# A change to a kernel

A Trainium2 kernel in raw Bass. Each change is traced through the code before it is run; then its result is given, and at the end why.

## The inputs

From the reference program:

~~~python
D_MODEL = 1024
BATCH = 1
SEQ = 256
DEPTH = 2
N_A_LAYERS = DEPTH // 2
N_B_LAYERS = DEPTH - N_A_LAYERS
MIX_W = D_MODEL
MEM_LEN = 256
MEM_HEADS = 4
MEM_HEAD_DIM = 64
MEM_W = MEM_HEADS * MEM_HEAD_DIM
SEQ_MIX_W = MIX_W - MEM_W
HGRN_EXPAND = 128
HGRN_HEADS = SEQ_MIX_W // HGRN_EXPAND
HGRN_DK = HGRN_EXPAND
HGRN_DV = SEQ_MIX_W // HGRN_HEADS
HGRN_CHUNK = 64
SB_HEAD_DIM = 64
SB_HEADS = SEQ_MIX_W // SB_HEAD_DIM
SB_BLOCK = 128
A_IN_W = 4 * SEQ_MIX_W + MEM_W
B_IN_W = SEQ_MIX_W + MEM_W
N_GROUPS = 4
EXPERTS_PER_GROUP = 4
N_EXPERTS = N_GROUPS * EXPERTS_PER_GROUP
TOP_K_IN_GROUP = 2
D_EXPERT = 256
DEEPNORM_ALPHA = (2 * DEPTH) ** 0.25
DEEPNORM_BETA = (8 * DEPTH) ** -0.25
LN_EPS = 1e-5
RMS_EPS = 1e-6
DEPTH_2 = 1
N_MIXERS = 2
N_ATTN_LAYERS = (DEPTH_2 + N_MIXERS - 1) // N_MIXERS
N_SSM_LAYERS = DEPTH_2 // N_MIXERS
ATTN_HEAD_DIM = 64
ATTN_HEADS = D_MODEL // ATTN_HEAD_DIM
Q_BLOCK = 128
SSM_EXPAND = 2
SSM_D_INNER = SSM_EXPAND * D_MODEL
SSM_HEAD_DIM = 64
def setup_inputs(seed=0):
    out = dict(first_inputs(seed))
    for name, value in second_inputs(seed + 1).items():
        if name != "x":
            out[name + "_2"] = value
    return out
def setup_inputs(seed=0):
    import zlib
    import numpy as np
    out = dict(_drawn_inputs(seed))
    spreads = {}
    factors = {'mem': 3.185,
     'a_gnorm': 8.0,
     'w_mem_kv': 3.141,
     'b_group': 8.0,
     'b_router': 8.0,
     'ln_mix_b_2': 2.844,
     'ffn_conv_b_2': 8.0,
     'ln_ffn_b_2': 2.956,
     'ple_b_gate_2': 24.108}
    for name, (base, spread) in spreads.items():
        noise = np.random.default_rng([zlib.crc32(name.encode()), seed]).standard_normal(out[name].shape)
        drawn = base * np.exp(spread * noise) if base else spread * noise
        out[name] = __import__('jax').numpy.asarray(drawn.astype(out[name].dtype))
    for name, factor in factors.items():
        out[name] = (out[name] * factor).astype(out[name].dtype)
    return out
~~~

## The kernel

This version passes the check below. Parts that the changes do not touch are left out, as marked.

~~~python
import math
from contextlib import ExitStack
import concourse.bass as bass
from concourse import mybir
F32 = mybir.dt.float32
F32R = mybir.dt.float32r
I32 = mybir.dt.int32
I8 = mybir.dt.int8
ALU = mybir.AluOpType
ACT = mybir.ActivationFunctionType
AX = mybir.AxisListType.X
P = 128
D = 1024
T = 256
TB = T // P
KC = D // P
# ... lines 17 to 21 left out
GROUPS = 4
PER_GROUP = 4
EXPERTS = GROUPS * PER_GROUP
PAIRS = EXPERTS // 2
SLOTS = 64
# ... lines 27 to 41 left out
_sizes = [("A_Q", 3), ("A_F", 3), ("A_IG", 6), ("A_QM", 1), ("MK0", 1), ("MV0", 1),
          ("MV1", 1), ("O0", 4), ("MK1", 1), ("E0", 0), ("B_V", 3), ("B_KQ", 7),
# ... lines 44 to 52 left out
STREAM = []
for _p in range(PAIRS):
    STREAM += [("G", 2 * _p + _e, _half) for _half in range(2) for _e in range(2)]
# ... lines 56 to 62 stand in the diff
GU_AT = [STREAM.index(("G", 2 * _p, 0)) for _p in range(PAIRS)]
DN_AT = [STREAM.index(("D", 2 * _p, 0)) for _p in range(PAIRS)]
def fills(h):
# ... lines 66 to 81 left out
    for layer in range(2):
# ... lines 83 to 102 left out
for _j, _w in enumerate("aaa"):
# ... lines 104 to 110 left out
_unit("MK1", AT["MK1"], 1, [7], "a")
_unit("B_V0", AT["B_V"], 2, [0, 2], "av")
_unit("B_V1", AT["B_V"] + 2, 1, [1], "v")
for _j, _name in enumerate(("B_K0", "B_Q0", "B_QM", "B_K1", "B_Q1", "B_K2", "B_Q2")):
# ... lines 115 to 124 left out
def drained_by(name, who):
    upto = _order[:_order.index(name) + 1]
    return sum(who in UNITS[u][3] for u in upto)
def free_waits(name):
    i = _order.index(name)
    last = {}
# ... lines 131 to 134 left out
class Tally:
    def __init__(self, eng, sem):
        self.eng, self.sem, self.n, self.dyn = eng, sem, 0, None
# ... lines 138 to 141 left out
    def settle(self, but=0):
        n = self.n - but
        self.eng.wait_ge(self.sem, n if self.dyn is None else self.dyn + n)
# ... lines 145 to 148 left out
        self.dyn, self.at, self.per = i * per, self.n, per
# ... lines 150 to 152 left out
def build(nc, a, out, FAST_LIMIT=SLOTS):
    ctx = ExitStack()
    with ctx:
        starts = {}
        def sb(name, shape, dt=F32):
            starts[name] = (nc.sbuf_base + 31) // 32 * 32
            return ctx.enter_context(nc.sbuf_tensor(name, shape, dt))
        def over(name, of, shape, dt=F32, at=0):
            return nc.alloc_sbuf_tensor_at(name, shape, dt, offset=starts[of] + 4 * at)
        sems = {}
        def sem(name):
            if name not in sems:
                sems[name] = ctx.enter_context(nc.semaphore(name))
            return sems[name]
# ... lines 167 to 170 left out
        xt = sb("xt", [P, 2, KC, T], F32R)
        xt_hi, xt_lo = xt[:, 0, :, :], xt[:, 1, :, :]
        mixed = sb("mixed", [P, TB, D])
        gain = sb("gain", [P, 2, D])
        mt_hi = sb("mt_hi", [P, KC, T], F32R)
        mt_lo = sb("mt_lo", [P, KC, T], F32R)
        perm = sb("perm", [P, TB, 2 * P], F32R)
        perm_t = sb("perm_t", [P, 2, T], F32R)
        ht_hi = sb("ht_hi", [P, 2, 2, T], F32R)
        ht_lo = sb("ht_lo", [P, 2, 2, T], F32R)
        mem_k = sb("mem_k", [P, 2, 2, T])
        mem_v = sb("mem_v", [P, 2, TB, MEM_W])
        ident = sb("ident", [P, P])
        ident_r = sb("ident_r", [P, P], F32R)
# ... lines 185 to 187 left out
        before = sb("before", [P, P])
# ... lines 189 to 192 left out
        slot_no = sb("slot_no", [P, P])
# ... lines 194 to 197 left out
        r_w = sb("r_w", [P, 2, KC, 20])
        ln_fm = sb("ln_fm", [P, 2, 2, KC])
# ... lines 200 to 202 left out
        f_w = sb("f_w", [P, KC, 2, 16], F32R)
# ... lines 204 to 216 left out
        slot_gate = sb("slot_gate", [P, 2, 2])
        arena = sb("arena", [P, 9216])
        hi_as_raw = over("hi_as_raw", "w_hi", [P, RING, HALF])
# ... lines 220 to 225 stand in the diff
        def ar(at, *dims):
            n = 1
            for d in dims:
# ... lines 229 to 237 left out
        x_plain = ar(0, KC, P)
        small_w = ar(7680, 3, 160)
        r_beta = ar(8192, 2, KC, 20)
        r_part = ar(8512, 2, 4, 20)
        x_hi, x_lo = (t[:].rearrange("p (b k) t -> p b (k t)", b=TB) for t in (xt_hi, xt_lo))
        xt_raw = ar(0, KC, T)
# ... lines 244 to 257 left out
        drained_a, drained_v = sem("drained_a"), sem("drained_v")
# ... lines 259 to 272 left out
        perms = [perm, perm_t]
        slots_t = ht_lo
        def slots_of(p):
            return slots_t[:, p // 2 % 2, p % 2, :] if p < PAIRS - 1 else perm[:, 0, :]
# ... lines 277 to 429 left out
        r_at = rt[:, 202:234].rearrange("p (b e) -> p b e", b=2)
# ... lines 431 to 524 left out
        c_rows = perm[:].rearrange("p b t -> p (b t)")[:, 0:384]
# ... lines 526 to 552 left out
        MOE_SEMS = ("perm_ready", "turned_perm", "perm_out", "gathered", "xg_out", "y_sum", "y_hi", "y_lo",
                    "slot_gates", "gates_out", "again_turned", "again_out")
        silu_ready, h_ready, h_turned, ht_ready = (sem(n) for n in ("silu_ready", "h_ready", "h_turned", "ht_ready"))
        def gu_used(p):
            return GU_AT[p] + 4
        def gu_bank(p):
# ... lines 559 to 564 stand in the diff
            at = 4 * ((j + 1) % 2) + 2 * q
            return psum[:, at:at + 2, :]
        def again(b):
# ... lines 568 to 570 left out
        def small_parts(part):
            return [(f_w[:, :, part, :], small_w[:, 2, 0:128].rearrange("p (k e) -> p k e", k=KC))]
        @block.tensor
        def _(pe):
            def mm(o, l, r, start, stop, skip=False):
                return pe.matmul(o, l, r, start=start, stop=stop, skip_group_check=skip)
            def free(name):
                for u in free_waits(name):
                    for who, s in (("a", drained_a), ("v", drained_v)):
                        if who in UNITS[u][3]:
                            pe.wait_ge(s, drained_by(u, who))
# ... lines 582 to 591 left out
            def fm_products(h, bank, xh, xl, after=nothing):
                wh, wl = (w_half(h, w).rearrange("p (k n) -> p k n", k=8) for w in (w_hi, w_lo))
                for n, (c, k) in enumerate([(c, k) for c in range(2) for k in range(KC)]):
                    ws = slice(P * c, P * c + P)
                    for i, (x, w) in enumerate(passes(xh[:, k, :], xl[:, k, :], wh[:, k, ws], wl[:, k, ws])):
                        last = mm(psum[:, bank, T * c:T * c + T], w, x, n == 0 and i == 0,
                                  n == 2 * KC - 1 and i == 2, skip=True)
                    if n == 2 * KC - 1:
                        last.then_inc(half_used, 1)
                    after((n + 1) / (2 * KC))
            def first_half(name, after=nothing):
# ... lines 603 to 605 left out
                for part in range(2):
                    for x, ready, w, (split, n) in (
# ... lines 608 to 612 left out
                        for c in range(2):
                            for k in range(4 * part, 4 * part + 4):
                                begins = part == 0 and w is wh and x is xt_hi and (c, k) == (0, 0)
                                ends = part == 1 and w is wl and (c, k) == (1, KC - 1)
                                last = mm(psum[:, bank, T * c:T * c + T], w[:, k, P * c:P * c + P], x[:, k, :],
                                          begins, ends, skip=True)
                            after(part, w is wh and x is xt_hi, c)
# ... lines 620 to 624 left out
            def tm256_block(name, b, xh, xl, after=nothing, ks=range(KC)):
# ... lines 626 to 628 left out
                for k in ks:
                    ts = slice(P * b, P * b + P)
                    for i, (x, w) in enumerate(passes(xh[:, k, ts], xl[:, k, ts], wh[:, k, :], wl[:, k, :])):
                        last = mm(psum[:, banks[0], 256 * b:256 * b + 256], x, w,
                                  b == 0 and k == 0 and i == 0, b == 1 and k == KC - 1 and i == 2, skip=True)
# ... lines 634 to 648 left out
            def tm_block(h, half, b, bank, xh, xl, fresh=True):
# ... lines 650 to 652 left out
                for kk in range(4):
                    k = 4 * half + kk
                    for i, (x, w) in enumerate(passes(xh[:, k, ts], xl[:, k, ts], wh[:, kk, :], wl[:, kk, :])):
                        last = mm(psum[:, bank, :], x, w, fresh and k == 0 and i == 0, k == KC - 1 and i == 2,
                                  skip=True)
# ... lines 658 to 662 left out
            def mark(banks):
                for bank in banks:
                    mm(psum[:, bank, :], zeros_r[:], zeros_r[:].rearrange("p (o n) -> p o n", o=1)
                       .to_broadcast([P, 4, P]), True, True, skip=True).then_inc(sem("marked"), 1)
# ... lines 667 to 734 left out
            def a_step(st):
# ... lines 736 to 738 left out
                else:
                    pe.wait_ge(drained_a, drained_by(f"A_Q{p}", "a"))
# ... lines 741 to 798 left out
            pe.wait_ge(drained_a, drained_by("MK0", "a"))
# ... lines 800 to 802 left out
            pe.wait_ge(drained_a, drained_by("MV0", "a"))
# ... lines 804 to 874 left out
            def raw_logits(layer, b):
                for k in range(KC):
                    if k % 4 == 0:
                        pe.wait_ge(sem("raw_out"), 4 * layer + 2 * b + k // 4 + 1)
                    last = mm(psum[:, 4 + b, 0:20], xt_raw[:, k, P * b:P * b + P], r_w[:, layer, k, :],
                              k == 0, k == KC - 1)
                last.then_inc(sem("raw_logits"), 1)
            def logits_of(w, n, b, bank):
                for k in range(KC):
                    for i, x in enumerate((xt_hi, xt_lo)):
                        last = mm(psum[0:2 * n, bank, P * b:P * b + P], w[:, k, :, :].rearrange("p a e -> p (a e)"),
                                  x[:, k, P * b:P * b + P], k == 0 and i == 0, k == KC - 1 and i == 1)
# ... lines 887 to 894 left out
            def experts(layer):
                s = {n: sem(f"{n}{layer}") for n in MOE_SEMS}
                base = AT[f"E{layer}"]
                zeros_row = zeros_r[:].rearrange("p (o n) -> p o n", o=1).to_broadcast([P, 4, P])
# ... lines 899 to 914 left out
                if layer == 0:
                    fm_half("MK1", mt_hi, mt_lo, between)
# ... lines 917 to 925 left out
                def gather_block(g, r, bank, b):
                    for k in range(2 * r, 2 * r + 2):
                        for x in (x_hi, x_lo):
                            last = mm(psum[:, bank, T * (k % 2):T * (k % 2) + T], x[:, b, P * k:P * k + P],
                                      perms[g % 2][:, b, :], b == 0 and k % 2 == 0 and x is x_hi,
                                      b == 1 and k % 2 == 1 and x is x_lo, skip=True)
                    if b:
                        last.then_inc(s["gathered"], 1)
                def gather_piece(g, r, bank):
# ... lines 935 to 940 stand in the diff
                def turn_perm(p):
                    for b in range(TB):
                        last = mm(psum[:, 5, T + P * b:T + P * b + P],
                                  perms[p // 2 % 2][:, b, P * (p % 2):P * (p % 2) + P], ident_r[:], True, True)
                    last.then_inc(s["turned_perm"], 1)
                def gates_of(g):
                    if g == 0:
                        pe.wait_ge(sem("gated"), layer + 1)
                    for q in range(2):
                        for e in range(2):
                            j = 2 * q + e
                            for b in range(TB):
                                last = mm(psum[SLOTS * e:SLOTS * e + SLOTS, 5, q:q + 1],
                                          perms[g % 2][:, b, SLOTS * j:SLOTS * j + SLOTS].bitcast(F32),
                                          r_gate[:, b, 4 * g + j:4 * g + j + 1], b == 0, b == 1, skip=True)
                    last.then_inc(s["slot_gates"], 1)
                def scatter_block(p, c, y, b):
                    last = mm(psum[:, 2 * b + c, :], slots_of(p)[:, P * b:P * b + P], y[:, c, :],
                              False, p == PAIRS - 1 and y is y_of(p)[1], skip=True)
# ... lines 960 to 985 left out
                    turn_part(turn_set, norm_no, 0, 1)
                def weights_in(n):
                    pe.wait_ge(slab_sem(layer, n), landed_at(layer, n))
# ... lines 989 to 996 stand in the diff
                        for e in range(2):
                            weights_in(n + e)
                        w = [slab(layer, n + e).rearrange("p (k n) -> p k n", k=4) for e in range(2)]
# ... lines 1000 to 1006 stand in the diff
                                          xs[:, k, SLOTS * j:SLOTS * j + SLOTS], w[e][:, kk, :],
                                          k == 0, k == KC - 1, skip=True)
                                if layer == 0 and (p, k, e) == (0, 0, 0):
# ... lines 1010 to 1013 left out
                def turn_h(p):
                    pe.wait_ge(h_ready, pair_of(layer, p + 1))
# ... lines 1016 to 1018 left out
                def down(p, cs=range(2)):
                    n = DN_AT[p]
                    pe.wait_ge(ht_ready, pair_of(layer, p + 1))
# ... lines 1022 to 1024 left out
                    for c in cs:
                        for f in range(2):
                            for e in range(2):
                                last = mm(psum[SLOTS * e:SLOTS * e + SLOTS, Y_BANK[c], :],
                                          ht[:, p % 2, f, SLOTS * e:SLOTS * e + SLOTS],
                                          w[e][:, f, 512 * c:512 * c + 512], f == 0, f == 1, skip=True)
# ... lines 1031 to 1034 left out
                def hooks(p):
                    g = p // 2
                    def after(k):
                        if k != 2:
                            return
                        if p == 0 and layer == 0:
                            pe.wait_ge(drained_a, drained_by("MK1", "a"))
                        if p == 1:
                            pe.wait_ge(s["perm_out"], 1)
# ... lines 1044 to 1054 stand in the diff
                            pe.wait_ge(s["perm_out"], p + 1)
                            turn_h(p - 1)
                        if p > 1 and g < GROUPS - 1:
                            gather_two(p)
                    return after
                def short_path():
                    for p in range(PAIRS):
# ... lines 1062 to 1069 stand in the diff
                    turn_h(PAIRS - 1)
                    down(PAIRS - 2, (1,))
                    for c in range(2):
# ... lines 1073 to 1075 left out
                def dense_path():
                    xd = x_slots[0]
                    def down_all(p):
                        n = DN_AT[p]
                        pe.wait_ge(ht_ready, pair_of(layer, p + 1))
                        for e in range(2):
                            weights_in(n + e)
                            w = slab(layer, n + e).rearrange("p (k n) -> p k n", k=2)
                            for c in range(2):
                                for b in range(TB):
                                    for f in range(2):
                                        last = mm(psum[:, 2 * b + c, :], ht[:, e, f, P * b:P * b + P],
                                                  w[:, f, 512 * c:512 * c + 512], False, False, skip=True)
                        last.then_inc(slab_used, 2)
                    pe.wait_ge(s["xg_out"], 4)
                    if layer == 0:
                        pe.wait_ge(drained_a, drained_by("MK1", "a"))
                    for b in range(TB):
                        for k in range(KC):
# ... lines 1095 to 1099 left out
                    for p in range(PAIRS):
                        if p:
                            pe.wait_ge(ht_ready, pair_of(layer, p))
                        for half in range(2):
                            for e in range(2):
# ... lines 1105 to 1107 left out
                                for b in range(TB):
                                    for kk in range(4):
                                        k = 4 * half + kk
                                        last = mm(psum[:, 4 + 2 * e + b, :], xd[:, k, P * b:P * b + P], w[:, kk, :],
                                                  k == 0, k == KC - 1)
# ... lines 1113 to 1115 left out
                        pe.wait_ge(h_ready, pair_of(layer, p + 1))
# ... lines 1117 to 1123 left out
                    for b in range(TB):
                        for c in range(2):
                            mm(psum[:, 2 * b + c, :], zeros_r[:], zeros_row, False, True, skip=True)\
# ... lines 1127 to 1137 stand in the diff
                    short_path()
            pe.wait_ge(small_l, 1)
            pe.wait_ge(sem("both_ready"), 1)
# ... lines 1141 to 1158 left out
            def scores(u):
                kind, p = B_UNITS[u]
                if u in B_NEEDS:
                    pe.wait_ge(drained_v, drained_by(B_NEEDS[u], "v"))
# ... lines 1163 to 1174 left out
                for hh in range(2):
                    mm(o[hh][:, 0:T], b_k[rows[hh], p, 0:P], b_q[rows[hh], p, :], True, False, skip=True)
                for hh in range(2):
                    mm(o[hh][:, T:T + P], b_k[rows[hh], p, P:T], b_q[rows[hh], p, P:T], False, False, skip=True)
                for hh in range(2):
                    last = mm(two_blocks(o[hh]), ident_r[:], twice(bias_sb_r), False, True, skip=True)
# ... lines 1181 to 1183 left out
            def twice(v):
                return v[:].rearrange("p (o t) -> p o t", o=1).to_broadcast([P, 2, P])
            def middle(u):
# ... lines 1187 to 1192 left out
                for hh in range(2):
                    o, sp = psum[:, slot(u) + hh, :], b_s[:, p % 2, hh, :]
                    mm(o[:, 0:384], neg_from[:], sp[:, 0:384], False, False, skip=True)
                    last = mm(o[:, P:T], neg_ones[:], sp[:, T:384], False, True, skip=True)
                last.then_inc(sem("sb_log"), 1)
            def product(u):
                kind, p = B_UNITS[u]
                if kind == "M":
                    pe.wait_ge(sem("mem_pt"), 4 + 2 * p + 2)
                    for m in range(2):
                        for hh in range(2):
                            h = 2 * p + hh
                            last = mm(psum[64 * hh:64 * hh + 64, slot(u), 0:T], mem_v[:, 1, m, 64 * h:64 * h + 64],
                                      mem_work(1, h)[:, m, :], m == 0, m == 1, skip=True)
# ... lines 1207 to 1263 left out
            def fox_scores(p):
                if p % 2 == 0:
                    pe.wait_ge(drained_a, drained_by(f"C_Q{p // 2}", "a"))
                    pe.wait_ge(drained_v, drained_by(f"C_K{p // 2}", "v"))
# ... lines 1268 to 1275 left out
                for hh in range(2):
                    h = 2 * p + hh
                    mm(o[hh][:, 0:384], c_pick[:, h:h + 1].to_broadcast([P, P]), c_rows,
                       False, False, skip=True)
# ... lines 1280 to 1347 left out
            def up_pair(j, h, i=None):
                for q in range(2):
                    pe.wait_ge(lo_split, h + q + 1 if i is None else i * 4 + (h + q + 1))
# ... lines 1351 to 1372 left out
            def gate_tile(n, after=nothing):
# ... lines 1374 to 1376 left out
                for k in range(KC):
# ... lines 1378 to 1383 left out
                    for i, (x, w) in enumerate(passes(xt_hi[:, k, ts], xt_lo[:, k, ts], wh, wl)):
                        last = mm(o, x, w, k == 0 and i == 0 and n < len(GATE_TILES) - 1, k == KC - 1 and i == 2,
                                  skip=True)
# ... lines 1387 to 1402 left out
        def _(act):
            own = Tally(act, sem("act_own"))
            done = [0]
            def fn(o, i, f, **kw):
                return act.activation(o, i, f, **kw)
            limit = [AT["E0"]]
            def round_to(upto):
                while done[0] < min(upto, limit[0]):
# ... lines 1411 to 1416 left out
                    fn(w_half(h, w_hi), w_half(h, raw), ACT.Copy).then_inc(hi_split, 1)
# ... lines 1418 to 1427 left out
            def split_block(s, b):
                for c in range(2):
                    act.wait_ge(tr_done, s + 2 * b + c + 1)
                    fn(of_block(xt_hi, b)[:, c, :, :], turned(b)[:, c, :, :], ACT.Copy).then_inc(tr_hi, 1)
            def copy_unit(name, dst, bank, scale=1.0, f=ACT.Copy):
                used(UNITS[name][0] + UNITS[name][1] - 1)
                fn(dst, psum[:, bank, 0:dst.free_size()], f, scale=scale).then_inc(drained_a, 1)
# ... lines 1435 to 1440 left out
            for h in range(3):
# ... lines 1442 to 1444 left out
                fn(w_hi[:, h, 0:HALF // 2], raw[:, h, 0:HALF // 2], ACT.Copy).then_inc(sem("first_hi"), 1)
# ... lines 1446 to 1448 left out
                fn(w_hi[:, h, HALF // 2:], raw[:, h, HALF // 2:], ACT.Copy).then_inc(hi_split, 1)
# ... lines 1450 to 1454 left out
            act.dma_start(f_bias[:], a["attn_b_f_2"].to_broadcast([P, 16])).then_inc(small_in, 16)
            act.dma_start(conv[:], a["conv"]).then_inc(small_in, 16)
            act.dma_start(ln_fm[:], a["ln_fm"]).then_inc(small_in, 16)
            act.dma_start(gain[:, 0, 0:SEQ_W], a["a_gnorm"].to_broadcast([P, SEQ_W])).then_inc(rows_in, 16)
# ... lines 1459 to 1492 left out
            def a_drain(name):
                if name == "A_IG0":
# ... lines 1495 to 1497 left out
                    last.then_inc(drained_a, 1)
                elif name == "A_IG1":
# ... lines 1500 to 1505 left out
                    last.then_inc(drained_a, 1)
                elif name == "A_IG2":
# ... lines 1508 to 1510 left out
                    last.then_inc(drained_a, 1)
# ... lines 1512 to 1517 left out
            for n, h in enumerate(A_HALVES):
# ... lines 1519 to 1532 left out
            def mem_pt(layer, h, bank):
                act.wait_ge(sem("mem_turned"), 4 * layer + h + 1)
                fn(mem_work(layer, h).rearrange("p m t -> p (m t)"), psum[:, bank, :], ACT.Copy)\
# ... lines 1536 to 1548 left out
            def expert_gains(layer):
                for i, v in enumerate((a["ln_ffn_g"], a["ln_ffn_b"])):
                    act.dma_start(ffn_gain[:, i, :], v[layer].rearrange("(o d) -> o d", o=1).to_broadcast([P, D]))\
                        .then_inc(sem("ffn_gain_in"), 16)
            def experts(layer):
                base = AT[f"E{layer}"]
                s = {n: sem(f"{n}{layer}") for n in MOE_SEMS}
                def raw_sum(b):
                    for c in range(2):
                        act.wait_ge(sem("sum_seen"), 4 * layer + 2 * b + c + 1)
                        fn(x_res[:, b, 512 * c:512 * c + 512], psum[:, 2 * b + c, :], ACT.Copy)\
                            .then_inc(sem("sum_ready"), 1)
                def raw_out(b):
                    for c in range(2):
                        act.wait_ge(sem("raw_turned"), 4 * layer + 2 * b + c + 1)
                        fn(xt_raw[:, 4 * c:4 * c + 4, P * b:P * b + P], turned(b)[:, c, :, :], ACT.Copy)\
                            .then_inc(sem("raw_out"), 1)
                def round_x(b):
                    act.wait_ge(ln_done, 8 * layer + 2 * b + 2)
                    act.wait_ge(half_used, AT[f"O{layer}"] + 4)
                    fn(x_hi[:, b, :], x_res[:, b, :], ACT.Copy).then_inc(sem("x_rounded"), 1)
# ... lines 1570 to 1575 left out
                round_x(1)
                if layer == 0:
                    copy_unit("MK1", mem_k[:, 1, :, :].rearrange("p c t -> p (c t)"), 7)
# ... lines 1579 to 1585 stand in the diff
                    act.wait_ge(slab_used, len(STREAM) * layer + gu_used(p))
                    if p >= 2:
                        act.wait_ge(h_ready, pair_of(layer, p - 1))
                    fn(ex_s[:, p % 2, 0, :], psum[:, gu_bank(p), 0:256], ACT.Silu).then_inc(silu_ready, 1)
                def take_h(p):
                    act.wait_ge(h_turned, pair_of(layer, p + 1))
                    if p >= 2:
                        act.wait_ge(slab_used, len(STREAM) * layer + dn_used(p - 2))
                    fn(ht[:, p % 2, :, 0:P], psum[:, 5, 0:2 * P].rearrange("p (f t) -> p f t", f=2), ACT.Copy)\
                        .then_inc(ht_ready, 1)
                def round_y(p, cs=range(2)):
                    for c in cs:
# ... lines 1598 to 1601 left out
                        fn(y_of(p)[0][:, c, :], psum[:, Y_BANK[c], :], ACT.Copy).then_inc(s["y_hi"], 1)
                def short_path():
                    for p in range(PAIRS):
# ... lines 1605 to 1611 stand in the diff
                        if 0 < p < PAIRS - 1:
                            round_y(p - 1)
                    round_y(PAIRS - 2, (0,))
# ... lines 1615 to 1618 left out
                def dense_path():
                    for b in range(TB):
                        act.wait_ge(s["again_turned"], b + 1)
                        for c in range(2):
                            last = fn(x_slots[0][:, 4 * c:4 * c + 4, P * b:P * b + P], again(b)[:, c, :, :], ACT.Copy)
                        last.then_inc(s["again_out"], 1)
                    for p in range(PAIRS):
                        act.wait_ge(slab_used, len(STREAM) * layer + gu_used(p))
                        if p:
                            act.wait_ge(h_ready, pair_of(layer, p))
# ... lines 1629 to 1632 left out
                        act.wait_ge(h_turned, pair_of(layer, p + 1))
                        if p:
                            act.wait_ge(slab_used, len(STREAM) * layer + dn_used(p - 1))
                        for e in range(2):
# ... lines 1637 to 1644 stand in the diff
                act.wait_ge(s["xg_out"], 4)
                for b in range(TB):
                    fn(psum[:, 2 * b:2 * b + 2, :], x_res[:, b, :].rearrange("p (c n) -> p c n", c=2), ACT.Copy)
# ... lines 1648 to 1654 left out
            fn(mem_v[:, 1, :, :].rearrange("p m c -> p (m c)"), psum[:, 3, :], ACT.Copy).then_inc(drained_a, 1)
# ... lines 1656 to 1658 left out
            act.wait_ge(drained_a, drained_by("MV1", "a"))
# ... lines 1660 to 1663 left out
            def split_first(s, base):
                for c in range(2):
                    act.wait_ge(tr_done, s + c + 1)
                    fn(x_plain[:, 4 * c:4 * c + 4, :], turned(0)[:, c, :, :], ACT.Copy).then_inc(sem("plain_in"), 1)
                for c in range(2):
                    act.wait_ge(sem("plain_in"), NATIVE.index(base) + c + 1)
                    fn(of_block(xt_hi, 0)[:, c, :, :], x_plain[:, 4 * c:4 * c + 4, :], ACT.Copy).then_inc(tr_hi, 1)
# ... lines 1671 to 1674 left out
            def split_other(s):
                for c in range(2):
                    act.wait_ge(tr_done, s + 2 + c + 1)
                    fn(of_block(xt_hi, 1)[:, c, :, :], turned(1)[:, c, :, :], ACT.Copy).then_inc(tr_hi, 1)
# ... lines 1679 to 1704 left out
            def out_high(at, u, chunk):
                act.wait_ge(sem("unit_out"), at + u + 1)
                fn(mt_hi[:, chunk, :], psum[:, slot(u), 0:T], ACT.Copy).then_inc(sem("unit_hi"), 1)
            for u in range(10):
# ... lines 1709 to 1714 left out
                if u == 5:
                    act.wait_ge(drained_v, drained_by("B_Q2", "v"))
# ... lines 1717 to 1725 left out
                if u == 4:
                    act.wait_ge(drained_v, drained_by("B_K2", "v"))
# ... lines 1728 to 1739 left out
            fn(ht_hi[:, 0, :, :].rearrange("p k t -> p (k t)"), psum[:, 7, :], ACT.Copy).then_inc(tr_hi, 1)
            act.wait_ge(sem("c_turned"), 1)
            fn(c_rows[:, 0:P], psum[:, 6, 0:P], ACT.Copy)
            fn(c_rows[:, P:384], psum[:, 6, 0:T], ACT.Copy).then_inc(sem("c_split"), 1)
# ... lines 1744 to 1755 left out
            def fox_pt(p):
# ... lines 1757 to 1759 left out
                fn(c_pt[:, p % 2, :, :], psum[:, slot(p):slot(p) + 2, 0:384], ACT.Copy).then_inc(sem("fox_pt"), 1)
            for u in range(10):
                if u >= 2:
                    out_high(8, u - 2, u - 2)
                if u == 6:
                    act.wait_ge(drained_v, drained_by("C_K3", "v"))
# ... lines 1766 to 1780 left out
                if u == 5:
                    act.wait_ge(drained_a, drained_by("C_Q3", "a"))
# ... lines 1783 to 1794 left out
            def ff_pair(j, i=None):
# ... lines 1796 to 1800 left out
                else:
# ... lines 1802 to 1804 left out
                    fn(w_half(hh, w_hi), w_half(hh, raw), ACT.Copy).then_inc(hi_split, 1)
# ... lines 1806 to 1820 left out
                else:
# ... lines 1822 to 1824 left out
                    fn(w_half(hh, w_hi), w_half(hh, raw), ACT.Copy).then_inc(hi_split, 1)
# ... lines 1826 to 1835 left out
            def row_round(j):
# ... lines 1837 to 1839 left out
                fn(mt_hi[:, q:q + 2, :].rearrange("p k t -> p (k t)"), ff_a[:, 2 * j:2 * j + 2, :]
                   .rearrange("p k t -> p (k t)"), ACT.Copy).then_inc(sem("fa_hi"), 1)
# ... lines 1842 to 1866 left out
        def _(dve):
# ... lines 1868 to 1983 left out
            def a_scale(st):
# ... lines 1985 to 1989 left out
                dve.wait_ge(drained_a, drained_by(f"A_Q{p}", "a"))
# ... lines 1991 to 2033 left out
            for n, h in enumerate(A_HALVES):
# ... lines 2035 to 2041 left out
                if 3 * n < N_STEPS <= 3 * n + 3:
                    dve.wait_ge(drained_a, drained_by("A_IG2", "a"))
                    dve.wait_ge(rows_in, 16)
                    dve.tensor_tensor(hg[:], hg[:], gain[:, 0, 0:SEQ_W].rearrange("p (o n) -> p o n", o=1)
                                      .to_broadcast([P, TB, SEQ_W]), ALU.mult).then_inc(sem("gate_ready"), 1)
# ... lines 2047 to 2136 left out
            def expert_norm(n, ready, s, base):
                first = 3 + 2 * n
                for b in range(TB):
# ... lines 2140 to 2148 left out
                    for c, cs in enumerate(halves):
# ... lines 2150 to 2152 left out
                    for c, cs in enumerate(halves):
# ... lines 2154 to 2177 left out
            def place(layer, g):
                at = r_at[:, :, 4 * g:4 * g + 4].rearrange("p b (e o) -> p b e o", o=1)
                dve.tensor_tensor(perms[g % 2][:].rearrange("p b (e t) -> p b e t", t=SLOTS),
                                  slot_no[:, 0:SLOTS].rearrange("p (b e t) -> p b e t", b=1, e=1)
# ... lines 2182 to 2187 stand in the diff
                def measure(b):
                    for c in range(2):
                        dve.bn_stats(stats[:, b, c, :], psum[:, 2 * b + c, :]).then_inc(sum_seen, 1)
# ... lines 2191 to 2213 left out
                def rest_x(b):
                    dve.wait_ge(sem("x_rounded"), 2 * layer + b + 1)
                    rest(x_lo[:, b, :], x_res[:, b, :], x_hi[:, b, :]).then_inc(sem("x_rest"), 1)
# ... lines 2217 to 2242 left out
            def choose(layer):
                other = r_fours.rearrange("p g (o e) -> p g o e", o=1).to_broadcast([P, 10, 4, 4])
                own_one = r_fours.rearrange("p g (e o) -> p g e o", o=1).to_broadcast([P, 10, 4, 4])
                least = order_min[:].rearrange("p (g e) f -> p g e f", g=1).to_broadcast([P, 10, 4, 4])
# ... lines 2247 to 2252 left out
                mask = r_og.rearrange("p (b g o) -> p b g o", b=2, o=1).to_broadcast([P, 2, 4, 4])
                own.link(dve.scalar_tensor_tensor(r_chosen.rearrange("p (b g e) -> p b g e", b=2, e=4),
                                                  rank[:, :, 1:5, :], 2.0, mask, ALU.is_lt, ALU.mult))
                dve.nop().then_inc(sem("chosen"), 1)
            def place_slots(layer):
                dve.wait_ge(sem("counted"), 2 * layer + 1)
# ... lines 2259 to 2265 stand in the diff
                                  r_top.rearrange("p (g o) -> p g o", o=1).to_broadcast([P, 10, 4]), ALU.subtract)\
                    .then_inc(sem("top_less"), 1)
            def weigh(layer):
# ... lines 2269 to 2276 left out
                own.link(dve.scalar_tensor_tensor(r_gate, r_gate, 1.0 / ALPHA,
                                                  r_m[:, 2, :].rearrange("p (b o) -> p b o", o=1)
                                                  .to_broadcast([P, 2, 16]), ALU.mult, ALU.mult))
                dve.nop().then_inc(sem("gated"), 1)
            def experts(layer):
                base = AT[f"E{layer}"]
# ... lines 2283 to 2289 stand in the diff
                    dve.tensor_copy(slot_gate[:, g % 2, :], psum[:, 5, 0:2]).then_inc(s["gates_out"], 1)
                def take_perm(p):
                    dve.wait_ge(s["turned_perm"], p + 1)
                    dve.tensor_copy(slots_of(p), psum[:, 5, T:2 * T]).then_inc(s["perm_out"], 1)
                def hidden(p):
                    dve.wait_ge(silu_ready, pair_of(layer, p + 1))
                    dve.wait_ge(s["gates_out"], p // 2 + 1)
                    if p >= 2:
                        dve.wait_ge(h_turned, pair_of(layer, p - 1))
                    dve.scalar_tensor_tensor(ex_h[:, p % 2, 0, :], psum[:, gu_bank(p), 256:512],
                                             slot_gate[:, p // 2 % 2, p % 2:p % 2 + 1], ex_s[:, p % 2, 0, :],
                                             ALU.mult, ALU.mult).then_inc(h_ready, 1)
# ... lines 2302 to 2306 left out
                def short_path():
                    for p in range(PAIRS):
# ... lines 2309 to 2312 left out
                        if p % 2 and g < GROUPS - 2:
                            place(layer, g + 2)
# ... lines 2315 to 2318 left out
                def dense_path():
                    for p in range(PAIRS):
                        dve.wait_ge(silu_ready, pair_of(layer, p + 1))
                        if p:
                            dve.wait_ge(h_turned, pair_of(layer, p))
# ... lines 2324 to 2328 left out
                        last.then_inc(h_ready, 1)
# ... lines 2330 to 2367 left out
            def out_low(at, u, chunk):
                dve.wait_ge(sem("unit_hi"), at + u + 1)
                rest(mt_lo[:, chunk, :], psum[:, slot(u), 0:T], mt_hi[:, chunk, :]).then_inc(sem("unit_taken"), 1)
# ... lines 2371 to 2505 left out
            def row_rest(j):
                dve.wait_ge(sem("fa_hi"), j + 1)
                q = 2 * (j % 4)
                rest(mt_lo[:, q:q + 2, :].rearrange("p k t -> p (k t)"),
                     ff_a[:, 2 * j:2 * j + 2, :].rearrange("p k t -> p (k t)"),
                     mt_hi[:, q:q + 2, :].rearrange("p k t -> p (k t)")).then_inc(sem("fa_lo"), 1)
# ... lines 2512 to 2580 left out
~~~

## The check

Each version is built for the chip and then run in the instruction-level simulator with its race detector on. The run must end, and the outputs must be finite and agree with the reference within bounds. A version can fail by a data race, a semaphore race, a deadlock, NaN or inf, wrong values, a read of memory that it has not written, or a refusal by the build. The simulator fills memory that was never written with NaN and refuses most reads of bytes that still belong to an earlier tile.

## Change 1, to the kernel above

~~~diff
--- before.py
+++ after.py
@@ -56,7 +56,7 @@
     if _p:
         STREAM += [("D", 2 * _p - 2 + _e, 0) for _e in range(2)]
 STREAM += [("D", EXPERTS - 2 + _e, 0) for _e in range(2)]
-FIRST_BANKS = (0, 1, 2, 3)
+FIRST_BANKS = (4, 5, 6, 7, 0, 1, 2, 3)
 Y_BANK = (6, 4)
 PIECE_BANK = ((6, 7), Y_BANK)
 HELD = 5
@@ -220,6 +220,8 @@
         lo_as_raw = over("lo_as_raw", "w_lo", [P, RING, HALF])
         x_slots = [over("x_slots0", "mt_hi", [P, KC, T]), over("x_slots1", "mt_lo", [P, KC, T])]
         ht = over("ht", "ht_hi", [P, 2, 2, T])
+        x_both = over("x_both", "mt_hi", [P, 2, KC, T])
+        perm_both = over("perm_both", "perm", [P, 2, TB, 2 * P], F32R)
         y_parts = [[over(f"y_{part}{i}", of, [P, 2, 512], F32R, at) for part, at in (("hi", a0), ("lo", a0 + 1024))]
                    for i, (of, a0) in enumerate((("arena", 2048), ("arena", 4096), ("mixed", 0), ("xt", 0), ("xt", 2048)))]
         psum = ctx.enter_context(nc.psum_tensor("psum", [P, 8, 512], F32))
@@ -559,6 +561,8 @@
             return 7 if p else 4
         def dn_used(p):
             return DN_AT[p] + 2
+        def in_slots(g, r):
+            return (4 * (g - 1) if g else 0) + r + 1
         def pair_of(layer, p):
             return PAIRS * layer + p
         def ff_banks(j, q):
@@ -935,6 +939,16 @@
                     pe.wait_ge(s["perm_ready"], g + 1)
                     for b in range(TB):
                         gather_block(g, r, bank, b)
+                def gather_first(b):
+                    pe.wait_ge(s["perm_ready"], b + 1)
+                    for k, bank in enumerate(FIRST_BANKS):
+                        if layer == 0 and b == 0 and bank == 7:
+                            pe.wait_ge(drained_a, drained_by("MK1", "a"))
+                        for x in (x_hi, x_lo):
+                            last = mm(psum[:, bank, :], x[:, b, P * k:P * k + P], perm_both[:, :, b, :],
+                                      b == 0 and x is x_hi, b == 1 and x is x_lo, skip=True)
+                        if b and k % 2:
+                            last.then_inc(s["gathered"], 1)
                 def gather_two(p):
                     for i in range(2):
                         gather_piece(p // 2 + 1, 2 * (p % 2) + i, PIECE_BANK[p > 0][i])
@@ -989,8 +1003,6 @@
                 def gate_up(p, after=nothing):
                     if p > 1:
                         pe.wait_ge(h_ready, pair_of(layer, p))
-                    if p == 1:
-                        pe.wait_ge(s["xg_out"], 6)
                     xs = x_slots[p // 2 % 2]
                     for half in range(2):
                         n = GU_AT[p] + 2 * half
@@ -1000,7 +1012,7 @@
                         for kk in range(4):
                             k = 4 * half + kk
                             if p % 2 == 0 and k % 2 == 0:
-                                pe.wait_ge(s["xg_out"], 4 * (p // 2) + k // 2 + 1)
+                                pe.wait_ge(s["xg_out"], in_slots(p // 2, k // 2))
                             for e in range(2):
                                 j = 2 * (p % 2) + e
                                 last = mm(psum[SLOTS * e:SLOTS * e + SLOTS, gu_bank(p), :],
@@ -1044,11 +1056,7 @@
                         if p % 2 == 0:
                             gates_of(g)
                         turn_perm(p)
-                        if p == 1:
-                            pe.wait_ge(h_ready, pair_of(layer, 1))
-                        if p < 2:
-                            gather_two(p)
-                        else:
+                        if p > 1:
                             scatter(p - 2, range(TB) if p - 2 < PAIRS - HELD else range(1))
                         if p:
                             pe.wait_ge(s["gates_out"], g + 1)
@@ -1062,8 +1070,8 @@
                         g = p // 2
                         gate_up(p, hooks(p))
                         if p:
-                            if g < GROUPS - 1:
-                                pe.wait_ge(s["xg_out"], 4 * (g + 1) + 2 * (p % 2) + 2)
+                            if 0 < g < GROUPS - 1:
+                                pe.wait_ge(s["xg_out"], in_slots(g + 1, 2 * (p % 2) + 1))
                             if p < PAIRS - 1:
                                 down(p - 1)
                     down(PAIRS - 2, (0,))
@@ -1127,11 +1135,9 @@
                                 .then_inc(sem("moe_done"), 1)
                     for c in range(2):
                         turn_part(turn_set, norm_no, 0, c)
-                pe.wait_ge(s["perm_ready"], 1)
                 for b in range(TB):
                     pe.wait_ge(sem("x_rest"), 2 * layer + b + 1)
-                    for r, bank in enumerate(FIRST_BANKS):
-                        gather_block(0, r, bank, b)
+                    gather_first(b)
                 with pe.If(load > FAST_LIMIT):
                     dense_path()
                 with pe.Else():
@@ -1579,7 +1585,7 @@
                 act.wait_ge(sem("placed"), layer + 1)
                 load = act.value_load(load_max[0:1, 0:1], min_val=0, max_val=T)
                 def take_piece(g, r, bank):
-                    act.wait_ge(s["gathered"], 4 * g + r + 1)
+                    act.wait_ge(s["gathered"], in_slots(g, r))
                     fn(x_slots[g % 2][:, 2 * r:2 * r + 2, :], slots_x(psum[:, bank, :]), ACT.Copy)\
                         .then_inc(s["xg_out"], 1)
                 def silu(p):
@@ -1605,7 +1611,7 @@
                         g = p // 2
                         if p:
                             take_h(p - 1)
-                        if g < GROUPS - 1:
+                        if 0 < g < GROUPS - 1:
                             for i in range(2):
                                 take_piece(g + 1, 2 * (p % 2) + i, PIECE_BANK[p > 0][i])
                         silu(p)
@@ -1637,8 +1643,12 @@
                             last = fn(ht[:, e, :, :], psum[:, 4 + e, :].rearrange("p (f t) -> p f t", f=2), ACT.Copy)
                         last.then_inc(ht_ready, 1)
                     round_to(base + 2)
-                for r, bank in enumerate(FIRST_BANKS):
-                    take_piece(0, r, bank)
+                for r in range(4):
+                    act.wait_ge(s["gathered"], r + 1)
+                    bank = FIRST_BANKS[2 * r]
+                    for g in range(2):
+                        last = fn(x_slots[g][:, 2 * r:2 * r + 2, :], psum[:, bank:bank + 2, T * g:T * g + T], ACT.Copy)
+                    last.then_inc(s["xg_out"], 1)
                 act.wait_ge(sem("top_less"), layer + 1)
                 fn(r_exp, r_exp, ACT.Exp).then_inc(sem("routed_exp"), 1)
                 act.preload_act_table_set("silu_and_others")
@@ -2182,6 +2192,12 @@
                                   .to_broadcast([P, TB, 4, SLOTS]),
                                   at.to_broadcast([P, TB, 4, SLOTS]), ALU.is_equal)\
                     .then_inc(sem(f"perm_ready{layer}"), 1)
+            def place_first(layer, b):
+                at = r_at[:, b, 0:8].rearrange("p (g e o) -> p g e o", g=2, o=1).to_broadcast([P, 2, 4, SLOTS])
+                dve.tensor_tensor(perm_both[:, :, b, :].rearrange("p g (e t) -> p g e t", t=SLOTS),
+                                  slot_no[:, 0:SLOTS].rearrange("p (g e t) -> p g e t", g=1, e=1)
+                                  .to_broadcast([P, 2, 4, SLOTS]), at, ALU.is_equal)\
+                    .then_inc(sem(f"perm_ready{layer}"), 1)
             def mix_norm(layer):
                 n, ready = 2 * layer, projected(layer)
                 sum_seen = sem("sum_seen")
@@ -2259,7 +2275,8 @@
                 dve.tensor_reduce(load_max[:], psum[:, 6, 32:48], AX, ALU.max).then_inc(sem("placed"), 1)
                 own.link(dve.scalar_tensor_tensor(r_at.rearrange("p b e -> p (b e)"), psum[:, 6, 0:32], 1.0,
                                                   r_chosen, ALU.add, ALU.mult))
-                place(layer, 0)
+                place_first(layer, 0)
+                place_first(layer, 1)
             def less_top():
                 own.link(dve.tensor_reduce(r_top, r_fours, AX, ALU.max))
                 dve.tensor_tensor(r_exp.rearrange("p (g e) -> p g e", e=4), r_fours,
@@ -2283,7 +2300,6 @@
                 s = {n: sem(f"{n}{layer}") for n in MOE_SEMS}
                 split_to(base)
                 weigh(layer)
-                place(layer, 1)
                 def take_gates(g):
                     dve.wait_ge(s["slot_gates"], g + 1)
                     dve.wait_ge(s["turned_perm"], 2 * g + 1)
~~~

### Trace

1. The diff in order.
 - `FIRST_BANKS` becomes (4,5,6,7,0,1,2,3).
 - `x_both` spans `mt_hi` onward; `perm_both` spans `perm` onward.
 - `in_slots(g, r)` gives new counts.
 - `gather_first(b)` fills eight PSUM banks from `perm_both`, incrementing `gathered`.
 - `gate_up` loses the `xg_out` ≥ 6 wait and counts through `in_slots`.
 - The hook loses the `h_ready` wait and `gather_two` for p = 0, 1.
 - `short_path` skips the `xg_out` wait at g = 0.
 - The PE entry calls `gather_first`.
 - ACT: `take_piece` counts, the guard `0 < g`, and four initial steps copying to both `x_slots`.
 - DVE: `place_first` replaces `place(layer, 0)` and `place(layer, 1)`.

2. Overlay extents. `perm` is [P, 2, 256] of 4 bytes, 2048 B per partition, a multiple of 32. `perm_t` [P, 2, 256] is declared next, also 2048 B. `perm_both` is 4096 B, and its g stride of 512 elements puts g = 0 on `perm` and g = 1 on `perm_t`, with b at stride 256 in both. It ends where `ht_hi` begins. `x_both` is 16384 B over `mt_hi` and `mt_lo`, 8192 B each, and no printed line uses it. No extra bytes are allocated.

3. `place_first` operands. `r_at[:, b, 0:8]` splits into g = 2, e = 4, o = 1 and broadcasts to [P, 2, 4, 64]. `slot_no[:, 0:64]` broadcasts to the same shape, and the output splits 256 into 4 × 64. Each has the partition plus three dims. Expert 4g+e is compared into g's columns 64e onward, the layout `place` gives. Both calls follow `own.link` on the instruction writing `r_at`. The link body is left out, but the next instruction, `place(layer, 0)`, consumed that same result there before. Calls b = 0 and 1 write all 4096 B under `perm_both`, raising `perm_ready` to 1 and 2.

4. Does PE read an unwritten half? `gather_first(0)` waits `perm_ready` ≥ 1 and reads `perm_both[:, :, 0, :]`, both groups for block 0. `gather_first(1)` waits ≥ 2. The enclosing loop waits `x_rest` at 2·layer+b+1 first. Each read has its own writer's increment.

5. The matmul at k = 0: bank 4, stationary `x[:, b, 0:128]`, moving [P, 2, 256] = 512 columns, exactly one 2 KiB bank. The 2-D output with a 3-D moving operand also occurs in `mark`. Start is set at b = 0 with `x_hi`, once per bank, and the other three products accumulate. The Trainium skill's PSUM page says `first_mm` clears the bits of one bank in the quadrants written, so one group per bank cannot be damaged by another. k = 3 takes bank 7, k = 4 bank 0, k = 7 bank 3.

6. Initial copies. At b = 1 the odd k increment `gathered`: k = 1 to 1, k = 3 to 2, k = 5 to 3, k = 7 to 4. ACT for r = 0, 1, 2, 3 reads bank pairs from `FIRST_BANKS[2*r]` = 4, 6, 0, 2. These are features 2r and 2r+1, and columns 256g onward go to `x_slots[g]`. By each wait both banks are finished and PE is on other banks, so no collision. Only the g = 1 copy increments `xg_out`. The skill calls ACT's queue strict FIFO, which places the g = 0 copy before it.

7. Could earlier contents of banks 4 to 7 still be in use? Bank 7 holds MK1: at layer 0, b = 0 PE waits `drained_by("MK1", "a")`, and ACT's `copy_unit("MK1", ...)` precedes its gather waits, so no cycle appears. Bank 6 holds counts: the `load_max` reduction and the `r_at` instruction read it before `place_first` on DVE, and `perm_ready` follows both in the FIFO. Banks 4 and 5 held the raw logits, which feed `r_chosen` and `r_at`, so their reads precede `perm_ready` too. The middle routing lines are left out, and nothing printed reads these banks later.

8. Is the earlier write of `x_slots[1]` into `mt_lo` safe? MK1 reads `mt_hi` and `mt_lo` at layer 0; ACT's `copy_unit` waits on its use before the takes. The O projection is covered by `half_used` ≥ `AT[O]+4` in `round_x`. Both halves are free.

9. The counts. `in_slots` gives 1..4 for g = 0 and 1, 5..8 for g = 2, 9..12 for g = 3. Initial increments total 4. At p = 2 `gather_two` makes group 2 pieces r = 0, 1, counts 5, 6; p = 3 makes 7, 8; p = 4, 5 make 9 to 12. ACT skips g = 0 and takes the same pieces. PE after p = 2 waits `in_slots(2, 1)` = 6, after p = 3 waits 8, after p = 5 waits 12. At p = 6 `gate_up` needs 9..12. Every wait has a supply. Group 2 waits `perm_ready` ≥ 3, supplied by `place(layer, 2)` at p = 1; group 3 gets 4 at p = 3.

10. Does `place(layer, 2)` overwrite `perm` too soon? PE has issued all of `gather_first`, then `gates_of(0)` and both `turn_perm` calls. `take_perm(1)` waits `turned_perm` ≥ 2, after those in-order matmuls. Its exact position in DVE's p = 1 trip is left out, but the placement call and its surroundings are unchanged, while the removed PE reads of group 1 touched the other buffer. `place(layer, 3)` rewrites `perm_t` at p = 3, later than the sole group 1 gather.

11. Removed waits. The 6-count protected bank 7 from pair 0's pieces. Now `gate_up(0)` waits `xg_out` up to 4, emptying all eight banks, before `gate_up(1)` uses bank 7. The removed `h_ready` ≥ 1 protected bank 4 against a piece at p = 1, which no longer exists. `down(0)` writes banks 6 and 4: its `ht_ready` wait follows `take_h(0)`, `turn_h(0)` and `h_ready` 1, so the silu and hidden reads of bank 4 are done. Pair 0 itself writes bank 4 only after `xg_out` 1, and `gates_of(0)` writes bank 5 at k = 2, after `xg_out` 2.

12. Could p = 2's gathers into banks 6 and 4 overrun y? `scatter(0, ...)` now stands at p > 1 as before, with its y waits in left-out lines, and `gather_two(2)` follows it. ACT order at p = 2 is `take_h(1)`, takes 5 and 6, `silu(2)`, `round_y(1)`; PE's `down(1)` waits for `xg_out` 6. `x_slots[0]` is overwritten only after `gathered` 5, beyond all of `gate_up(1)`'s reads in PE order.

13. Dense branch: PE and ACT wait `xg_out` ≥ 4, now meaning all eight banks are emptied. Banks 0..3 take `x_res` and `x_slots[0]` is rewritten afterwards. The next layer's `MOE_SEMS` names carry the layer number, so skipped counts leave no residue.

14. Weighing: no fault follows from the printed lines. The riskiest new access is PE overwriting banks 4 to 7 straight after routing; the MK1 drain wait closes bank 7 and `perm_ready`, behind the DVE reads, closes the routing banks. What remains is left-out routing and aliasing code. The forecast is a pass.

Verdict before the run: it passes the check (chance of passing: 83 in 100).

### Result

The version read memory that it had not written, or went out of bounds.

~~~text
RuntimeError: Attempt to read data for sbuf tensor perm (id: 15) accessed memory that's potentially conflicting with
  - perm_both_55 (line 161, 
~~~

## Trying a fix

The message says that a read through tensor `perm` touched bytes that conflict with `perm_both`; it is cut after "line 161". The number 55 is part of the overlay's name, 15 is the id of `perm`. Change 1 lays `perm_both` over `perm` and `perm_t`, and `place_first` writes both groups through it. `gather_first` reads through the same name, but `gates_of(0)` and `turn_perm(0)` then read `perms[0]`, which is `perm`: the bytes now belong to another tensor. `perms[1]`, `perm_t`, has the same slip at p = 2. Step 2 checked only extents. Writing through the old names would move the refusal to `gather_first`. A repair can give all of these accesses one owner, with the layout kept: one allocation, with `perm` and `perm_t` as views. That also covers `slots_of`, `c_rows` and left-out uses. `x_both` is never accessed.

~~~diff
--- before.py
+++ after.py
@@ -175,6 +175,7 @@
         mt_hi = sb("mt_hi", [P, KC, T], F32R)
         mt_lo = sb("mt_lo", [P, KC, T], F32R)
-        perm = sb("perm", [P, TB, 2 * P], F32R)
-        perm_t = sb("perm_t", [P, 2, T], F32R)
+        perm_both = sb("perm", [P, 2, TB, 2 * P], F32R)
+        starts["perm_t"] = starts["perm"] + 8 * P * TB
+        perm, perm_t = perm_both[:, 0, :, :], perm_both[:, 1, :, :]
         ht_hi = sb("ht_hi", [P, 2, 2, T], F32R)
         ht_lo = sb("ht_lo", [P, 2, 2, T], F32R)
@@ -222,5 +223,4 @@
         ht = over("ht", "ht_hi", [P, 2, 2, T])
         x_both = over("x_both", "mt_hi", [P, 2, KC, T])
-        perm_both = over("perm_both", "perm", [P, 2, TB, 2 * P], F32R)
         y_parts = [[over(f"y_{part}{i}", of, [P, 2, 512], F32R, at) for part, at in (("hi", a0), ("lo", a0 + 1024))]
                    for i, (of, a0) in enumerate((("arena", 2048), ("arena", 4096), ("mixed", 0), ("xt", 0), ("xt", 2048)))]
~~~

Placement, gather, gate and turning now name one tensor, so this conflict cannot arise between them. The single allocation takes 4096 bytes, the sum of the former two, and keeps both offsets. Slices of `xt` already serve as views with `[:]` and `rearrange`. The `starts` entry keeps any left-out overlay on `perm_t` placed. Risks are a left-out use that needs a tensor handle rather than a view, and a bank or buffer race that the refusal hid; the printed waits show none. Chance of passing: 82 in 100.

The patched version passed the check.

The pass confirms that one allocation with two views removes the refusal; it was not run on a chip. The patch only quiets the check: addresses, values and waits stay as they were, and no overlap or part of the change is lost. The `starts["perm_t"]` line guards against a left-out use and answers no printed line, so it is not proven needed. The unused overlay `x_both` remains and could be dropped.

## Why change 1 failed

The deciding rule comes from the stated check and the message: most reads of bytes last written under another tensor are refused, even at equal addresses. Before the change, `place` wrote each group through `perms[g % 2]`, and the gather, gate and turning reads used that same list, so writer and reader always shared a tensor. The message names no instruction; in the printed lines of the short path the first read through `perm` after `place_first` is in `gates_of(0)`.

Only the checker objects, as far as the code shows (not run on a chip). Group 0 lies on `perm` and group 1 on `perm_t` at identical strides, and PE has waited for `perm_ready` 2 before the hook. The repair leaves those addresses and that order as they were; it corrects the ownership that the checker follows.

The trace in hindsight. Steps 2, 3, 4 and 10 hold the miss. Step 2 showed that g = 0 falls on `perm`, and step 3 noted that both calls write "all 4096 B under `perm_both`". Step 4 then checked only the reads in `gather_first`, made under the same name. Step 10 named `gates_of(0)` and both `turn_perm` calls but asked only whether `place(layer, 2)` overwrites too soon. It was assumed that equal addresses make a valid read. The stated check, together with `perms = [perm, perm_t]` and the `over(...)` line, showed the failure before the run.

Step 10 is also incomplete on `perm_t`. The gather is not its only reader: `gates_of(1)` at p = 2 and `turn_perm` at p = 2 and 3 read it too, so the rewrite at p = 3 was not closed by naming the gather. The patched version's pass shows no race there. Step 14's claim that no fault follows from the printed lines is false.

To carry over. When a change writes existing buffers through a new overlay, list every later read under the old names and check that a write under that name comes between. Reads through the overlay of bytes last written under an old name need the same check. Matching bytes and semaphores do not satisfy this checker, whereas slices of one allocated tensor do.
